# A change to a kernel

A Trainium2 kernel in raw Bass. Each change is traced through the code before it is run; then its result is given, and at the end why.

## The inputs

From the reference program:

~~~python
D_MODEL = 1024
BATCH = 1
SEQ = 2048
DEPTH = 1
CHUNK = 64
ROPE_THETA = 10000.0
EPS = 1e-6
NEG_INF = -1e30
ATT_HEAD_DIM = 64
ATT_WIDTH = D_MODEL // 2
ATT_HEADS = ATT_WIDTH // ATT_HEAD_DIM
ATT_KV_HEADS = ATT_HEADS // 4
ATT_GROUP = ATT_HEADS // ATT_KV_HEADS
KV_WIDTH = ATT_KV_HEADS * ATT_HEAD_DIM
WINDOW = 128
WINDOW_CHUNKS = WINDOW // CHUNK
WIN_KEYS = WINDOW_CHUNKS * CHUNK
HGRN_WIDTH = D_MODEL - ATT_WIDTH
HGRN_EXPAND = 128
HGRN_HEADS = HGRN_WIDTH // HGRN_EXPAND
HGRN_HEAD_K = HGRN_EXPAND
HGRN_HEAD_V = HGRN_WIDTH // HGRN_HEADS
D_MIX = ATT_WIDTH + HGRN_WIDTH
_IN_SIZES = (ATT_WIDTH, KV_WIDTH, KV_WIDTH, ATT_WIDTH,
             HGRN_WIDTH, HGRN_WIDTH, HGRN_WIDTH, HGRN_WIDTH)
P_IN = int(sum(_IN_SIZES))
SPLIT_POINTS = tuple(int(v) for v in np.cumsum(_IN_SIZES)[:-1])
kernel_name = "hybrid_swa_sink_hgrn2_block"
_drawn_inputs = setup_inputs
def setup_inputs(seed: int = 0) -> dict:
    key = jax.random.key(seed)
    ks = jax.random.split(key, 8)
    x = jax.random.normal(ks[0], (BATCH, SEQ, D_MODEL), jnp.float32)
    w_norm_pre = 1.0 + 0.01 * jax.random.normal(ks[1], (DEPTH, D_MODEL), jnp.float32)
    w_in = jax.random.normal(ks[2], (DEPTH, D_MODEL, P_IN), jnp.float32) * D_MODEL ** -0.5
    attn_sinks = 0.5 * jax.random.normal(ks[3], (DEPTH, ATT_HEADS), jnp.float32)
    hgrn_lb = 0.1 * jax.random.normal(ks[4], (DEPTH + 1, HGRN_WIDTH), jnp.float32)
    hgrn_norm = 1.0 + 0.01 * jax.random.normal(ks[5], (DEPTH, HGRN_HEAD_V), jnp.float32)
    w_out = jax.random.normal(ks[6], (DEPTH, D_MIX, D_MODEL), jnp.float32) * D_MIX ** -0.5
    w_norm_post = 1.0 + 0.01 * jax.random.normal(ks[7], (DEPTH, D_MODEL), jnp.float32)
    return {"x": x, "w_norm_pre": w_norm_pre, "w_in": w_in, "attn_sinks": attn_sinks,
            "hgrn_lb": hgrn_lb, "hgrn_norm": hgrn_norm, "w_out": w_out,
            "w_norm_post": w_norm_post}
def setup_inputs(seed=0):
    import zlib
    import numpy as np
    out = dict(_drawn_inputs(seed))
    spreads = {}
    factors = {'w_norm_pre': 3.397, 'attn_sinks': 64.0, 'hgrn_norm': 37.797, 'w_norm_post': 46.243}
    for name, (base, spread) in spreads.items():
        noise = np.random.default_rng([zlib.crc32(name.encode()), seed]).standard_normal(out[name].shape)
        drawn = base * np.exp(spread * noise) if base else spread * noise
        out[name] = __import__('jax').numpy.asarray(drawn.astype(out[name].dtype))
    for name, factor in factors.items():
        out[name] = (out[name] * factor).astype(out[name].dtype)
    return out
~~~

## The kernel

This version passes the check below. Parts that the changes do not touch are left out, as marked.

~~~python
import math
from contextlib import ExitStack
import numpy as np
import concourse.bass as bass
from concourse import mybir
FP32 = mybir.dt.float32
FP32R = mybir.dt.float32r
INT32 = mybir.dt.int32
ALU = mybir.AluOpType
ACT = mybir.ActivationFunctionType
AX = mybir.AxisListType
P = 128
SEQ, D_MODEL = 2048, 1024
N = 512
TILES = SEQ // N
KT = D_MODEL // P
CHUNK = 64
CHUNKS = N // CHUNK
PAIRS = N // P
HEADS = 4
QT = 4
EPS = 1e-6
NEG_INF = -1e30
SCALE = 0.125
ROPE_THETA = 10000.0
K_TILE, V_TILE = 0, 1
# ... lines 27 to 29 left out
WT = OUT0 + KT
ROPE_TILES = [K_TILE] + [Q0 + j for j in range(QT)]
RAW_SLOTS = 4
SPLIT_SLOT = [s for r in (4, 4, 4, 4, 4, 4, 4, 3, 3) for s in range(r)]
# ... lines 34 to 36 left out
XSQ = [s for s in range(PAIR0 + 3, OUT0) if (s - 1 - H0) % 4 != 0][:KT]
MIXA = {SCORES0 + CHUNKS + 3: (0, 1), SCORES0 + CHUNKS + 4: (2, 3)}
H_PARTS = {OUT0 + 1: (0, 1, 2), OUT0 + 2: (3, 4, 5), OUT0 + 3: (6, 7)}
XSUM = 2
def forget(h):
    return H0 + 4 * h
def query(h):
    return H0 + 4 * h + 1
def value(h):
    return H0 + 4 * h + 2
def gate(h):
    return H0 + 4 * h + 3
def before(w, slot):
    return next(v for v in range(w - 1, w - WT - 1, -1) if slot[v % WT] == slot[w])
def split_at(s):
    return [w for w in (s + 2, s + 3) if w - s == (2 if w % WT in (0, 1, 2, 31, 32, 33) else 3)]
def splits(t, s):
    return [t * WT + w for w in split_at(s) if t * WT + w < FRESH]
LATE = 6
FRESH = WT + LATE
DVE_LOW = range(H0 + 8, WT)
FIRST_SPLIT = 2
FIRST_SQUARES = (0, 2, 4, 6, 1, 3)
FIRST_POOL = 3
Y_POOL = (0, 2)
class Count:
    def __init__(self, sem, per_tile):
        self.sem, self.per_tile = sem, per_tile
    def start(self, engine):
        engine.sem_inc(self.sem, self.per_tile)
    def after(self, tile, i):
        assert -self.per_tile <= i < self.per_tile
        return tile * self.per_tile + (self.per_tile + i + 1)
def hybrid_block(nc, x, x_rows, weights, cos, sin, vectors, w_post, squares, out, kept):
    ctx = ExitStack()
    with ctx:
        def sb(name, shape, dt=FP32):
            return ctx.enter_context(nc.sbuf_tensor(name, [P] + shape, dt))
        def sem(name):
            return ctx.enter_context(nc.semaphore(name))
# ... lines 77 to 85 left out
        v_t = sb("v_t", [CHUNK + N])
        cos_t, sin_t = sb("cos_t", [N]), sb("sin_t", [N])
        f_a, f_b, f_c, f_d = (sb(f"f_{c}", [N]) for c in "abcd")
        g_a, g_b = sb("g_a", [N]), sb("g_b", [N])
        q_mid, k_mid = sb("q_mid", [N]), sb("k_mid", [N])
# ... lines 91 to 117 left out
        s_stats = sb("s_stats", [5, 4])
        top, s_max, s_sum, s_inv, sink_d = (s_stats[:, i, :] for i in range(5))
        o_sq, o_scale = v_r, v_r
        o_sq_hi, o_sq_lo = mix_hi[:, KT - 1, :], mix_lo[:, KT - 1, :]
        pair_state = h_mix[:, :].rearrange("p (q n) -> p q n", q=PAIRS)
        y_stats = sb("y_stats", [16])
        y_sq, y_bias, y_scale = y_stats[:, 0:8], y_stats[:, 8:12], y_stats[:, 12:16]
        eps = sb("eps", [1])
        bank = [ctx.enter_context(nc.psum_tensor(f"bank{i}", [P, N], FP32)) for i in range(8)]
        score_b, probs_b, att_b, tok_b, pair_b = bank[3:]
        def acc(w):
            return bank[w % 3]
        y_bank = (score_b, bank[2], bank[0], bank[1]), (probs_b, att_b, tok_b, pair_b)
        x_quarter = [sem(f"x_quarter{k}") for k in range(0, KT, 2)]
        tables_loaded = sem("tables_loaded")
        w_loaded = [sem(f"w_loaded{i}") for i in range(RAW_SLOTS)]
        w_saved = [sem(f"w_saved{i}") for i in range(max(SPLIT_SLOT) + 1)]
        w_ready = [sem(f"w_ready{i}") for i in range(max(SPLIT_SLOT) + 1)]
        swapped = [sem(f"swapped{i}") for i in range(2)]
        res_loaded = sem("res_loaded")
        stored = [sem(f"stored{i}") for i in range(2)]
        def count(name, per_tile):
            return Count(sem(name), per_tile)
        tile_done = count("tile_done", WT - 2)
        x_summed, y_done = count("x_summed", 1), count("y_done", 8)
        scored, turned, weighed = (count(n, CHUNKS) for n in ("scored", "turned", "weighed"))
        k_turned, v_turned, a_done, u_done = (count(n, HEADS) for n in ("k_turned", "v_turned", "a_done", "u_done"))
        o_done, o_summed = count("o_done", HEADS), count("o_summed", HEADS)
        hi_split = count("hi_split", WT)
        gate_ln, gate_sig = (count(n, QT + HEADS) for n in ("gate_ln", "gate_sig"))
        f_ln, f_sig, f_log, f_exp = (count(n, HEADS) for n in ("f_ln", "f_sig", "f_log", "f_exp"))
        p_exp, p_turned = count("p_exp", CHUNKS), count("p_turned", CHUNKS)
        k_ready, v_ready, o_squared, o_rstd = (count(n, HEADS) for n in ("k_ready", "v_ready", "o_squared", "o_rstd"))
        mixa_hi, mixh_hi = count("mixa_hi", QT), count("mixh_hi", HEADS)
        x_squared, h_hi_done = count("x_squared", KT), count("h_hi_done", KT)
        y_squared, x_rstd, y_rstd = count("y_squared", 8), count("x_rstd", 1), count("y_rstd", 4)
        act_step = count("act_step", 2 * (QT + HEADS) + 2 * HEADS + HEADS + 1 + 4)
        tile_read = count("tile_read", OUT0)
        roped = count("roped", len(ROPE_TILES))
        gate_arg = count("gate_arg", QT + HEADS)
        f_gate, f_scan = count("f_gate", HEADS), count("f_scan", HEADS)
        a_masked, state_done, o_gated, head_mixed = (count(n, HEADS) for n in ("a_masked", "state_done", "o_gated", "head_mixed"))
        m_sub, p_inv, gated = (count(n, CHUNKS) for n in ("m_sub", "p_inv", "gated"))
        h_lo_done = count("h_lo_done", KT)
        gate_done = count("gate_done", QT + HEADS)
        f_arg, f_d_scaled = count("f_arg", HEADS), count("f_d_scaled", HEADS)
        y_read, y_biased, finished = count("y_read", 8), count("y_biased", 1), count("finished", 8 - len(Y_POOL))
        dve_step = count("dve_step", 1 + len(ROPE_TILES) + CHUNKS * 4 + 1 + HEADS * 8)
        dve_setup, lb_step = sem("dve_setup"), sem("lb_step")
        act_setup, sum_step, vec_loaded = sem("act_setup"), sem("sum_step"), sem("vec_loaded")
        lo_split = count("lo_split", WT)
        k_mid_done, o_low = count("k_mid_done", HEADS), count("o_low", HEADS)
        p_normed = count("p_normed", CHUNKS)
        mixa_lo, mixh_lo = count("mixa_lo", QT), count("mixh_lo", HEADS)
        x_added = count("x_added", KT - 1)
        y_scaled, finished_pool = count("y_scaled", 2), count("finished_pool", 2)
        pool_sum = sem("pool_sum")
        def loaded(sems, uses, tile, i, n=1):
            return (sems, tile * (16 * n * uses) + 16 * n * (i + 1))
        def wait_raw(engine, i):
            engine.wait_ge(w_loaded[i % RAW_SLOTS], 16 * (i // RAW_SLOTS + 1))
        def uses(slot, start, end):
            return sum(SPLIT_SLOT[i % WT] == slot for i in range(start, end))
        def wait_saved(engine, i):
            slot = SPLIT_SLOT[i % WT]
            engine.wait_ge(w_saved[slot], 32 * uses(slot, LATE, min(i, FRESH)))
        def wait_slot(engine, tile, w):
            v = before(w, SPLIT_SLOT)
            if v % WT in (OUT0 + 3, WT - 1):
                engine.wait_ge(y_done.sem, y_done.after(tile, (3 if v % WT == OUT0 + 3 else 7) - (8 if v < 0 else 0)))
            else:
                place = v % WT - (v % WT > OUT0 + 3)
                engine.wait_ge(tile_done.sem, tile_done.after(tile, place - (tile_done.per_tile if v < 0 else 0)))
        def wait_split(engine, tile, w):
            slot, i = SPLIT_SLOT[w], tile * WT + w
            if i < FRESH:
                engine.wait_ge(lo_split.sem, lo_split.after(tile, w))
            else:
                engine.wait_ge(w_ready[slot], 32 * uses(slot, FRESH, i + 1))
        def chunk(c, n=1):
            return slice(c * CHUNK, (c + n) * CHUNK)
        def by_pair(ap):
            return ap.rearrange("p (q n) -> p q n", q=PAIRS)
        def pair(p):
            return slice(p * P, (p + 1) * P)
        block = ctx.enter_context(nc.Block())
        @block.sync
        def _(sp):
            def load_x(tile, k):
                if k == 0:
                    sp.wait_ge(h_lo_done.sem, h_lo_done.after(tile - 1, -1))
                    sp.wait_ge(x_squared.sem, x_squared.after(tile - 1, -1))
                    sp.wait_ge(finished.sem, finished.after(tile - 2, -1))
                    sp.wait_ge(finished_pool.sem, finished_pool.after(tile - 2, -1))
                sp.dma_start(x_in[:, k:k + 2, :],
                             x[bass.ts(tile, P), k * N:(k + 2) * N].rearrange("p (k n) -> p k n", n=N)).then_inc(x_quarter[k // 2], 16)
            def load_raw(i):
                if i >= RAW_SLOTS:
                    sp.wait_ge(lo_split.sem, lo_split.after(0, 0) + i - RAW_SLOTS)
                w, slot = i % WT, i % RAW_SLOTS
                sp.dma_start(w_raw[:, slot, :, :],
                             weights[w * P:(w + 1) * P, :].rearrange("p (k m) -> p k m", k=KT)).then_inc(w_loaded[slot], 16)
            def save_split(i):
                w, slot = i % WT, SPLIT_SLOT[i % WT]
                sp.wait_ge(lo_split.sem, lo_split.after(0, 0) + i)
                for part, rows in ((w_hi, kept[0]), (w_lo, kept[1])):
                    sp.dma_start(rows[w * P:(w + 1) * P, :].rearrange("p (k m) -> p k m", k=KT),
                                 part[:, slot, :, :].bitcast(FP32)).then_inc(w_saved[slot], 16)
            def load_split(tile, w):
                slot = SPLIT_SLOT[w]
                wait_slot(sp, tile, w)
                wait_saved(sp, tile * WT + w)
                for part, rows in ((w_hi, kept[0]), (w_lo, kept[1])):
                    sp.dma_start(part[:, slot, :, :].bitcast(FP32),
                                 rows[w * P:(w + 1) * P, :].rearrange("p (k m) -> p k m", k=KT)).then_inc(w_ready[slot], 16)
            def load_tables(t):
                sp.wait_ge(roped.sem, roped.after(t - 1, -1))
                sp.dma_start(cos_t[:, :], cos[bass.ts(t, P), :]).then_inc(tables_loaded, 16)
                sp.dma_start(sin_t[:, :], sin[bass.ts(t, P), :]).then_inc(tables_loaded, 16)
            def load_residual(t, half):
                k = half * KT // 2
                if t + 1 < TILES:
                    sp.wait_ge(h_lo_done.sem, h_lo_done.after(t + 1, k + KT // 2 - 1))
                else:
                    sp.wait_ge(h_lo_done.sem, h_lo_done.after(t, -1))
                    sp.wait_ge(x_squared.sem, x_squared.after(t, -1))
                    sp.wait_ge(finished.sem, finished.after(t - 1, -1))
                    sp.wait_ge(finished_pool.sem, finished_pool.after(t - 1, -1))
                sp.dma_start(x_in[:, k:k + KT // 2, :].rearrange("p (b h) n -> p b (h n)", h=2),
                             x_rows[bass.ds(t * N + half * 2 * P, 2 * P), :].rearrange("(b p) f -> p b f", p=P)).then_inc(res_loaded, 16)
# ... lines 248 to 273 left out
        def _(pe):
            for c in (tile_done, x_summed, y_done, scored, turned, weighed, k_turned, v_turned, a_done, u_done, o_done, o_summed):
                c.start(pe)
            def sum_x(tile):
                pe.wait_ge(y_read.sem, y_read.after(tile, -4))
                pe.wait_ge(x_added.sem, x_added.after(tile, KT - 2))
                pe.matmul(probs_b[:, :], ones, x_acc[:, :], start=True, stop=True).then_inc(x_summed.sem, 1)
            def products(w, m, last):
                k, part = m // 3, m % 3
                s = SPLIT_SLOT[w]
                stationary, moving = ((w_hi, h_hi), (w_lo, h_hi), (w_hi, h_lo))[part]
                mm = pe.matmul(acc(w)[:, :], stationary[:, s, k, :], moving[:, k, :],
                               start=(m == 0), stop=(m == 3 * KT - 1), skip_group_check=True)
                if last:
                    mm.then_inc(tile_done.sem, 1)
            def out_product(half, k, b, part):
                w = OUT0 + 4 * half + k // 2
                mix, weight = ((mix_hi, w_hi), (mix_lo, w_hi), (mix_hi, w_lo))[part]
                mm = pe.matmul(y_bank[half][b][:, :], mix[:, k, b * P:(b + 1) * P],
                               weight[:, SPLIT_SLOT[w], (k % 2) * 4:(k % 2) * 4 + 4, :].rearrange("p a m -> p (a m)"),
                               start=(k == 0 and part == 0), stop=(k == KT - 1 and part == 2), skip_group_check=True)
                if k == KT - 1 and part == 2:
                    mm.then_inc(y_done.sem, 1)
                return mm
            def scores(t, c):
                if c == 0:
                    pe.wait_ge(roped.sem, roped.after(t, QT))
                    pe.wait_ge(y_read.sem, y_read.after(t, -1))
                else:
                    pe.wait_ge(m_sub.sem, m_sub.after(t, c - 1))
                for b in range(4):
                    g, hp = b // 2, b % 2
                    mm = pe.matmul(score_b[:, pair(b)], queries[:, hp, c, :, :].rearrange("p j n -> p (j n)"),
                                   k_t[:, g, chunk(c, 2)], start=True, stop=True)
                mm.then_inc(scored.sem, 1)
            def turn(t, c):
                pe.wait_ge(gated.sem, gated.after(t, c - 1))
                pe.transpose(att_b[:, 2 * P:3 * P], v_t[:, chunk(c, 2)], ident)
                pe.wait_ge(p_normed.sem, p_normed.after(t, c))
                for b in range(4):
                    mm = pe.transpose(probs_b[:, pair(b)], probs[:, c % 2, b, :], ident)
                mm.then_inc(turned.sem, 1)
            def weigh(t, c):
                pe.wait_ge(p_turned.sem, p_turned.after(t, c))
                for g in range(2):
                    mm = pe.matmul(att_b[64 * g:64 * g + 64, 0:2 * P], v_tok[:, 64 * g:64 * g + 64],
                                   probs_t[:, 2 * P * g:2 * P * (g + 1)], start=True, stop=True)
                mm.then_inc(weighed.sem, 1)
            def head_turn(t, h):
                pe.wait_ge(k_mid_done.sem, k_mid_done.after(t, h))
                pe.wait_ge(o_rstd.sem, o_rstd.after(t, h - 1))
                for p in range(PAIRS):
                    mm = pe.transpose(tok_b[:, pair(p)], k_mid[:, pair(p)], ident)
                mm.then_inc(k_turned.sem, 1)
                pe.wait_ge(tile_read.sem, tile_read.after(t, value(h)))
                pe.wait_ge(o_gated.sem, o_gated.after(t, h - 1))
                for p in range(PAIRS):
                    mm = pe.transpose(pair_b[:, pair(p)], v_r[:, pair(p)], ident)
                mm.then_inc(v_turned.sem, 1)
            def head_products(t, h):
                pe.wait_ge(v_ready.sem, v_ready.after(t, h))
                for p in range(PAIRS):
                    mm = pe.matmul(pair_b[:, pair(p)], k_mid[:, pair(p)], q_mid[:, pair(p)], start=True, stop=True)
                mm.then_inc(a_done.sem, 1)
                pe.wait_ge(k_ready.sem, k_ready.after(t, h))
                for p in range(PAIRS):
                    mm = pe.matmul(tok_b[:, pair(p)], kv_tok[:, 0, pair(p)], kv_tok[:, 1, pair(p)], start=True, stop=True)
                mm.then_inc(u_done.sem, 1)
            def head_out(t, h):
                pe.wait_ge(a_masked.sem, a_masked.after(t, h))
                pe.wait_ge(state_done.sem, state_done.after(t, h))
                for p in range(PAIRS):
                    pe.matmul(pair_b[:, pair(p)], kv_tok[:, 1, pair(p)], a_t[:, pair(p)],
                              start=True, stop=False, skip_group_check=True)
                    mm = pe.matmul(pair_b[:, pair(p)], read_state[:, p, :], q_mid[:, pair(p)],
                                   start=False, stop=True, skip_group_check=True)
                mm.then_inc(o_done.sem, 1)
            def head_sum(t, h):
                pe.wait_ge(o_low.sem, o_low.after(t, h))
                pe.matmul(tok_b[:, :], ones_r[:, :], o_sq_hi, start=True, stop=False, skip_group_check=True)
                pe.matmul(tok_b[:, :], ones_r[:, :], o_sq_lo, start=False, stop=True,
                          skip_group_check=True).then_inc(o_summed.sem, 1)
# ... lines 356 to 379 left out
            for t in range(TILES):
                for w in range(OUT0):
# ... lines 382 to 384 left out
                    else:
                        pe.wait_ge(tile_read.sem, tile_read.after(t, w - 3))
                    for m in range(3 * KT):
                        if w == 0 and m % 3 == 0:
# ... lines 389 to 394 left out
                for i, (k, b) in enumerate(order):
                    for part in range(3):
# ... lines 397 to 399 left out
                        if part == 0 and k == 0 and b:
                            pe.wait_ge(tile_read.sem, tile_read.after(t, OUT0 - 4 + b))
                        if part == 0 and i % 8 == 0 and k == KT - 2:
                            pe.wait_ge(mixh_lo.sem, mixh_lo.after(t, HEADS - 2))
                        mm = out_product(0, k, b, part)
                    if i % 8 == 7:
                        mm.then_inc(tile_done.sem, 1)
                pe.wait_ge(mixh_lo.sem, mixh_lo.after(t, HEADS - 1))
                for b in range(4):
                    for part in range(3):
                        mm = out_product(0, KT - 1, b, part)
                for w in range(4):
                    wait_split(pe, t, OUT0 + 4 + w)
                    for b in range(4):
                        for k in (2 * w, 2 * w + 1):
                            for part in range(3):
                                mm = out_product(1, k, b, part)
                    if w < 3:
                        mm.then_inc(tile_done.sem, 1)
        @block.scalar
        def _(act):
            for c in (hi_split, gate_ln, gate_sig, f_ln, f_sig, f_log, f_exp, p_exp, p_turned, k_ready, v_ready,
                      o_squared, o_rstd, mixa_hi, mixh_hi, x_squared, h_hi_done, y_squared, x_rstd, y_rstd, act_step):
                c.start(act)
            act.dma_start(vec[:, :], vectors).then_inc(vec_loaded, 16)
            act.preload_act_table_set("natural_log_exp_and_others")
            for i in range(2):
                act.dma_start(sq_in[:, i, :], squares[:, i * P:(i + 1) * P]).then_inc(stored[1], 16)
            links = [0]
            def then(tile, instruction):
                instruction.then_inc(act_step.sem, 1)
                act.wait_ge(act_step.sem, act_step.after(tile, links[0]))
                links[0] += 1
            def split_hi(i):
                tile, w = divmod(i, WT)
                wait_slot(act, tile, w)
                wait_saved(act, i)
                wait_raw(act, i)
                act.activation(w_hi[:, SPLIT_SLOT[w], :, :], w_raw[:, i % RAW_SLOTS, :, :], ACT.Copy).then_inc(hi_split.sem, 1)
            def log1p_exp(tile, src, dst):
                then(tile, act.activation(dst, src, ACT.Abs))
                then(tile, act.activation(dst, dst, ACT.Exp, scale=-1.0))
                return act.activation(dst, dst, ACT.Ln, bias=1.0)
            def gate_first(t, i):
                act.wait_ge(tile_read.sem, tile_read.after(t, Z0 + i if i < QT else gate(i - QT)))
                act.wait_ge(gate_done.sem, gate_done.after(t, i - 1))
                log1p_exp(t, g_b[:, :], g_a[:, :]).then_inc(gate_ln.sem, 1)
            def gate_second(t, i):
                act.wait_ge(gate_arg.sem, gate_arg.after(t, i))
                act.activation(g_a[:, :], g_a[:, :], ACT.Exp).then_inc(gate_sig.sem, 1)
            def exp_scores(t, c):
                act.wait_ge(m_sub.sem, m_sub.after(t, c))
                act.activation(sink_d[:, :], sink_d[:, :], ACT.Exp, scale=SCALE)
                act.activation(probs[:, c % 2, :, :], probs[:, c % 2, :, :], ACT.Exp, scale=SCALE).then_inc(p_exp.sem, 1)
            def rstd(tile, src, dst, width, bias=eps[:, :]):
                then(tile, act.activation(dst, src, ACT.Ln, scale=1.0 / width, bias=bias))
                return act.activation(dst, dst, ACT.Exp, scale=-0.5)
            def square_x(tile, k):
                act.wait_ge(x_quarter[k // 2], 16 * (tile + 1))
                if k:
                    act.wait_ge(x_added.sem, x_added.after(tile, k - 2))
                dst = x_acc if k == 0 else x_sq
                act.activation(dst[:, :], x_in[:, k, :], ACT.Square).then_inc(x_squared.sem, 1)
            def round_h(tile, k):
                act.activation(h_hi[:, k, :], x_in[:, k, :], ACT.Copy, scale=w_pre[:, k:k + 1]).then_inc(h_hi_done.sem, 1)
            def square_y(t, half, b):
                i = 4 * half + b
                act.wait_ge(y_done.sem, y_done.after(t, i))
                act.wait_ge(y_squared.sem, y_squared.after(t, i - 1))
                act.activation(f_c[:, :], y_bank[half][b][:, :], ACT.Square, accum_out=y_sq[:, i:i + 1]).then_inc(y_squared.sem, 1)
            split_hi(0)
            act.wait_ge(vec_loaded, 16)
# ... lines 472 to 478 left out
            for i, k in enumerate(FIRST_SQUARES):
                steps = KT - i if i == len(FIRST_SQUARES) - 1 else 1
                act.activation(q_gate[:, k, :], x_in[:, k, :], ACT.Square).then_inc(x_squared.sem, steps)
            for h in range(2):
                act.dma_start(w_post_t[:, h, :], w_post[:, h * N:(h + 1) * N]).then_inc(stored[0], 16)
            act.wait_ge(dve_setup, 2)
            act.activation(lb_e[:, :], lb_e[:, :], ACT.Exp).then_inc(act_setup, 1)
            for t in range(TILES):
                links[0] = 0
                for s in range(WT):
                    c = s - SCORES0
                    h, kind = divmod(s - 1 - H0, 4) if H0 < s <= OUT0 else (0, None)
                    z = s - 1 - Z0 if 0 <= s - 1 - Z0 < QT else None
                    if s == XSUM:
                        act.wait_ge(x_summed.sem, x_summed.after(t, 0))
                        rstd(t, probs_b[:, :], x_scale[:, :], D_MODEL).then_inc(x_rstd.sem, 1)
                    for k in H_PARTS.get(s, ()) if t + 1 < TILES else ():
                        round_h(t + 1, k)
                    if s == K_TILE + 1:
                        for i in splits(t, s):
                            split_hi(i)
                    if s - 1 in ROPE_TILES:
                        r = ROPE_TILES.index(s - 1)
                        src, dst = ((f_a, f_b), (f_c, f_d))[r % 2]
                        act.wait_ge(tile_read.sem, tile_read.after(t, s - 1))
                        for b in range(4):
                            act.dma_start(dst[32 * b:32 * b + 32, :],
                                          src[32 * (b ^ 1):32 * (b ^ 1) + 32, :]).then_inc(swapped[r % 2], 16)
                    if z is not None:
                        gate_first(t, z)
                    if kind == 0:
                        act.wait_ge(tile_read.sem, tile_read.after(t, forget(h)))
                        log1p_exp(t, f_b[:, :], f_a[:, :]).then_inc(f_ln.sem, 1)
                    if kind == 1:
                        act.wait_ge(f_scan.sem, f_scan.after(t, h))
                        act.activation(f_b[:, :], f_c[:, :], ACT.Exp, scale=-1.0)
                        act.activation(to_mid[:, h % 2, :], g_mid[:, :], ACT.Exp)
                        act.activation(to_end[:, h % 2, :], by_pair(f_c[:, :])[:, :, P - 1], ACT.Exp)
                        act.activation(f_d[:, :], f_c[:, :], ACT.Exp).then_inc(f_exp.sem, 1)
                    if kind == 3:
                        gate_first(t, QT + h)
                    if 1 <= c <= CHUNKS:
                        act.wait_ge(turned.sem, turned.after(t, c - 1))
                        act.activation(v_tok[:, :], att_b[:, 2 * P:3 * P], ACT.Copy)
                        act.activation(probs_t[:, :], probs_b[:, :], ACT.Copy).then_inc(p_turned.sem, 1)
                    if 0 <= c < 3:
                        exp_scores(t, c)
                    if z is not None:
                        gate_second(t, z)
                    if kind == 0:
                        act.wait_ge(f_arg.sem, f_arg.after(t, h))
                        act.activation(f_a[:, :], f_a[:, :], ACT.Exp).then_inc(f_sig.sem, 1)
                    if kind == 3:
                        gate_second(t, QT + h)
                    for head in range(HEADS):
                        if s == gate(head) + 4:
                            act.wait_ge(head_mixed.sem, head_mixed.after(t, head))
                            act.activation(mix_hi[:, QT + head, :], h_mix[:, :], ACT.Copy).then_inc(mixh_hi.sem, 1)
                    for i in splits(t, s) if s != K_TILE + 1 else ():
                        split_hi(i)
                    if 3 <= c < CHUNKS:
                        exp_scores(t, c)
                    if kind == 0:
                        act.wait_ge(f_gate.sem, f_gate.after(t, h))
                        act.activation(f_b[:, :], f_b[:, :], ACT.Ln).then_inc(f_log.sem, 1)
                    for head in range(HEADS):
                        if s == gate(head):
                            act.wait_ge(k_turned.sem, k_turned.after(t, head))
                            act.activation(kv_tok[:, 0, :], tok_b[:, :], ACT.Copy).then_inc(k_ready.sem, 1)
                            act.wait_ge(v_turned.sem, v_turned.after(t, head))
                            act.activation(kv_tok[:, 1, :], pair_b[:, :], ACT.Copy).then_inc(v_ready.sem, 1)
                        if s == gate(head) + 2:
                            act.wait_ge(o_done.sem, o_done.after(t, head))
# ... lines 552 to 556 left out
                    for j in MIXA.get(s, ()):
                        act.wait_ge(gated.sem, gated.after(t, CHUNKS - 1))
                        act.activation(mix_hi[:, j, :], q_gate[:, QT + j, :], ACT.Copy).then_inc(mixa_hi.sem, 1)
                    if s in XSQ and t + 1 < TILES:
                        square_x(t + 1, XSQ.index(s))
                    if s == OUT0 + 4:
                        for b in range(4):
# ... lines 564 to 579 left out
        def _(dve):
            for c in (tile_read, roped, gate_arg, f_gate, f_scan, a_masked, state_done, o_gated,
                      head_mixed, m_sub, p_inv, gated, gate_done, f_arg, f_d_scaled, h_lo_done, y_read, y_biased, finished, dve_step):
                c.start(dve)
            links = [0]
            def then(tile, instruction):
                instruction.then_inc(dve_step.sem, 1)
                dve.wait_ge(dve_step.sem, dve_step.after(tile, links[0]))
                links[0] += 1
            def low_h(tile, k):
                dve.wait_ge(h_hi_done.sem, h_hi_done.after(tile, k))
                dve.scalar_tensor_tensor(h_lo[:, k, :], x_in[:, k, :], w_pre[:, k:k + 1], h_hi[:, k, :],
                                         ALU.mult, ALU.subtract).then_inc(h_lo_done.sem, 1)
            def split_lo(i):
                dve.wait_ge(hi_split.sem, hi_split.after(0, 0) + i)
                if i in (DVE_LOW.start, DVE_LOW.stop):
                    dve.wait_ge(lo_split.sem, lo_split.after(0, 0) + i - 1)
                s = SPLIT_SLOT[i % WT]
                dve.tensor_tensor(w_lo[:, s, :, :], w_raw[:, i % RAW_SLOTS, :, :], w_hi[:, s, :, :], ALU.subtract).then_inc(lo_split.sem, 1)
            dve.memset(ones, 1.0)
# ... lines 600 to 607 left out
            dve.memset(first_mask[:, CHUNK:P], 0.0)
            dve.wait_ge(hi_split.sem, hi_split.after(0, 0))
            dve.tensor_tensor(w_lo[:, 0, :, :], w_raw[:, 0, :, :], w_hi[:, 0, :, :], ALU.subtract).then_inc(lo_split.sem, 1)
            dve.wait_ge(vec_loaded, 16)
# ... lines 612 to 621 left out
            for i, k in enumerate(terms):
                dve.wait_ge(sum_step, len(own) + i)
                if i:
                    dve.wait_ge(x_squared.sem, x_squared.after(0, FIRST_POOL + i - 1))
                dve.tensor_tensor(x_acc[:, :], x_acc[:, :] if i else q_gate[:, own[0], :], q_gate[:, k, :],
                                  ALU.add).then_inc(sum_step, 1)
            dve.wait_ge(sum_step, len(own) + len(terms))
            dve.wait_ge(pool_sum, FIRST_POOL - 1)
            dve.tensor_tensor(x_acc[:, :], x_acc[:, :], x_sq[:, :], ALU.add).then_inc(x_added.sem, x_added.per_tile)
            dve.wait_ge(act_setup, 1)
            dve.tensor_tensor(lb_m[:, :], lb_e[:, 0:HEADS], lb_e[:, HEADS:], ALU.add).then_inc(lb_step, 1)
            dve.wait_ge(lb_step, 2)
            dve.reciprocal(lb_m[:, :], lb_m[:, :]).then_inc(lb_step, 1)
            dve.wait_ge(lb_step, 3)
            dve.tensor_tensor(lb[:, :], lb_e[:, 0:HEADS], lb_m[:, :], ALU.mult).then_inc(lb_step, 1)
            dve.wait_ge(lb_step, 4)
            dve.tensor_scalar(lb_rest[:, :], lb[:, :], -1.0, 1.0, ALU.mult, ALU.add)
            dve.tensor_scalar(sink8[:, :], sink_in, 1.0 / SCALE, None, ALU.mult)
            dve.wait_ge(stored[1], 32)
            def per_chunk(ap):
                return ap.rearrange("p (c n) -> p c n", n=CHUNK)
            def rope_copy(t, r):
                w = ROPE_TILES[r]
                src = (f_a, f_c)[r % 2]
                dve.wait_ge(tile_done.sem, tile_done.after(t, w))
                dve.wait_ge(k_mid_done.sem, k_mid_done.after(t, -1))
                dve.wait_ge(roped.sem, roped.after(t, r - 2))
                dve.tensor_copy(src[:, :], acc(w)[:, :]).then_inc(tile_read.sem, 1)
            def rope_turn(t, r):
                a, b = ((f_a, f_b), (f_c, f_d))[r % 2]
                if r == 0:
                    dve.wait_ge(tables_loaded, t * 32 + 32)
                    dve.tensor_tensor(cos_t[:, :], cos_t[:, :], x_scale[:, :], ALU.mult)
                    then(t, dve.tensor_tensor(sin_t[:, :], sin_t[:, :], x_scale[:, :], ALU.mult))
                dve.wait_ge(*loaded(swapped[r % 2], (3, 2)[r % 2], t, r // 2, 4))
                dve.tensor_tensor(a[:, :], a[:, :], cos_t[:, :], ALU.mult)
                then(t, dve.tensor_tensor(b[:, :], b[:, :], sin_t[:, :], ALU.mult))
                if r == 0:
                    for g in range(2):
                        rows = slice(64 * g, 64 * g + 64)
                        last = dve.tensor_tensor(k_t[rows, g, CHUNK:], a[rows, :], b[rows, :], ALU.add)
                else:
                    dve.wait_ge(stored[0], t * 32 + 32)
                    last = dve.tensor_tensor(queries[:, (r - 1) // 2, :, (r - 1) % 2, :], per_chunk(a[:, :]),
                                             per_chunk(b[:, :]), ALU.add)
                last.then_inc(roped.sem, 1)
            def gate_scale(t, w, i):
                dve.wait_ge(tile_done.sem, tile_done.after(t, w))
                dve.wait_ge(gate_done.sem, gate_done.after(t, i - 1))
                dve.tensor_tensor(g_b[:, :], acc(w)[:, :], x_scale[:, :], ALU.mult).then_inc(tile_read.sem, 1)
            def gate_first(t, i):
                dve.wait_ge(gate_ln.sem, gate_ln.after(t, i))
                dve.scalar_tensor_tensor(g_a[:, :], g_b[:, :], 0.0, g_a[:, :], ALU.min, ALU.subtract).then_inc(gate_arg.sem, 1)
            def gate_second(t, i, dst):
                dve.wait_ge(gate_sig.sem, gate_sig.after(t, i))
                if i < QT:
                    dve.tensor_tensor(dst, g_b[:, :], g_a[:, :], ALU.mult).then_inc(gate_done.sem, 1)
                else:
                    dve.scalar_tensor_tensor(dst, g_b[:, :], w_head, g_a[:, :], ALU.mult, ALU.mult).then_inc(gate_done.sem, 1)
            def mask_head(t, h):
                dve.wait_ge(a_done.sem, a_done.after(t, h))
                dve.tensor_scalar(read_state[:, 0, :], carry[:, h, :], to_mid[:, h % 2, 0:1], None, ALU.mult)
                dve.copy_predicated(by_pair(a_t[:, :]), causal.unsqueeze(1).broadcast_to([P, PAIRS, P]),
                                    by_pair(pair_b[:, :])).then_inc(a_masked.sem, 1)
# ... lines 686 to 699 left out
            def gate_head(t, h):
                dve.wait_ge(gate_done.sem, gate_done.after(t, QT + h))
                dve.wait_ge(o_squared.sem, o_squared.after(t, h))
                dve.tensor_tensor(h_mix[:, :], pair_b[:, :], z_r[:, :], ALU.mult).then_inc(o_gated.sem, 1)
            def mix_head(t, h):
                dve.wait_ge(o_rstd.sem, o_rstd.after(t, h))
                dve.wait_ge(o_gated.sem, o_gated.after(t, h))
                dve.tensor_tensor(h_mix[:, :], h_mix[:, :], o_scale[:, :], ALU.mult).then_inc(head_mixed.sem, 1)
            def softmax_first(t, c):
                pr = probs[:, c % 2, :, :]
                src = score_b[:, :].rearrange("p (b m) -> p b m", b=4)
                dve.wait_ge(scored.sem, scored.after(t, c))
                if c == 0:
                    then(t, dve.tensor_tensor(pr, src, first_mask[:, :].unsqueeze(1).broadcast_to([P, 4, P]), ALU.add))
                    src = pr
                then(t, dve.reduce_max(top[:, :], src, axis=AX.X))
                then(t, dve.tensor_tensor(s_max[:, :], top[:, :], sink8[:, :], ALU.max))
                dve.tensor_tensor(sink_d[:, :], sink8[:, :], s_max[:, :], ALU.subtract)
                dve.tensor_tensor(pr, src, s_max[:, :].unsqueeze(2).broadcast_to([P, 4, P]), ALU.subtract).then_inc(m_sub.sem, 1)
                if c == 0:
                    dve.memset(first_mask[:, 0:CHUNK], 0.0)
            def softmax_sums(t, c):
                dve.wait_ge(p_exp.sem, p_exp.after(t, c))
                dve.wait_ge(p_normed.sem, p_normed.after(t, c - 1))
                then(t, dve.reduce_sum(s_sum[:, :], probs[:, c % 2, :, :], axis=AX.X))
                then(t, dve.tensor_tensor(s_sum[:, :], s_sum[:, :], sink_d[:, :], ALU.add))
                dve.reciprocal(s_inv[:, :], s_sum[:, :]).then_inc(p_inv.sem, 1)
            def copy_y(t, half, b):
                dve.wait_ge(y_squared.sem, y_squared.after(t, 4 * half + b))
                dve.tensor_tensor(q_gate[:, 2 * b + half, :], y_bank[half][b][:, :], w_post_t[:, half, :], ALU.mult).then_inc(y_read.sem, 1)
            for t in range(TILES):
                links[0] = 0
                for s in range(WT):
                    c = s - SCORES0
                    h_of, kind = divmod(s - 1 - H0, 4) if H0 < s <= OUT0 else (0, None)
                    if 0 <= s - 1 - Z0 < QT:
                        gate_scale(t, s - 1, s - 1 - Z0)
                    if kind == 3:
                        gate_scale(t, gate(h_of), QT + h_of)
                    if kind == 0:
                        dve.wait_ge(tile_done.sem, tile_done.after(t, forget(h_of)))
                        dve.wait_ge(k_mid_done.sem, k_mid_done.after(t, h_of - 1))
                        dve.wait_ge(roped.sem, roped.after(t, QT))
                        dve.tensor_tensor(f_b[:, :], acc(forget(h_of))[:, :], x_scale[:, :], ALU.mult).then_inc(tile_read.sem, 1)
                    if s - 1 in ROPE_TILES:
                        rope_copy(t, ROPE_TILES.index(s - 1))
                    if s - 1 == V_TILE:
                        dve.wait_ge(tile_done.sem, tile_done.after(t, V_TILE))
                        dve.wait_ge(x_rstd.sem, x_rstd.after(t, 0))
                        dve.tensor_tensor(v_t[:, CHUNK:], acc(V_TILE)[:, :], x_scale[:, :], ALU.mult).then_inc(tile_read.sem, 1)
                    for h in range(HEADS):
                        if s == gate(h) + 3:
                            gate_head(t, h)
                        if s == gate(h) + 4:
                            mix_head(t, h)
                            if h == HEADS - 1:
                                dve.wait_ge(mixh_hi.sem, mixh_hi.after(t, h))
                                dve.tensor_tensor(mix_lo[:, KT - 1, :], h_mix[:, :], mix_hi[:, KT - 1, :], ALU.subtract).then_inc(mixh_lo.sem, 1)
                    if kind == 2:
                        dve.wait_ge(tile_done.sem, tile_done.after(t, query(h_of)))
                        dve.wait_ge(o_done.sem, o_done.after(t, h_of - 1))
                        dve.wait_ge(f_d_scaled.sem, f_d_scaled.after(t, h_of))
                        dve.tensor_tensor(q_mid[:, :], acc(query(h_of))[:, :], f_d[:, :], ALU.mult).then_inc(tile_read.sem, 1)
                        dve.wait_ge(head_mixed.sem, head_mixed.after(t, h_of - 1))
                        dve.wait_ge(tile_done.sem, tile_done.after(t, value(h_of)))
                        dve.tensor_tensor(v_r[:, :], acc(value(h_of))[:, :], x_scale[:, :], ALU.mult).then_inc(tile_read.sem, 1)
                        then(t, dve.tensor_tensor(to_next[:, :], to_end[:, h_of % 2, 0:PAIRS - 1], to_mid[:, h_of % 2, 1:], ALU.mult))
                    for k in H_PARTS.get(s, ()) if t + 1 < TILES else ():
                        low_h(t + 1, k)
                    if s - 2 in ROPE_TILES:
                        rope_turn(t, ROPE_TILES.index(s - 2))
                    if 0 <= c < CHUNKS:
                        softmax_first(t, c)
                    if 0 <= s - 1 - Z0 < QT:
                        gate_first(t, s - 1 - Z0)
                    if kind == 0:
                        dve.wait_ge(f_ln.sem, f_ln.after(t, h_of))
                        dve.scalar_tensor_tensor(f_a[:, :], f_b[:, :], 0.0, f_a[:, :], ALU.min, ALU.subtract).then_inc(f_arg.sem, 1)
                    if kind == 1:
                        dve.wait_ge(f_exp.sem, f_exp.after(t, h_of))
                        dve.tensor_tensor(f_d[:, :], f_d[:, :], x_scale[:, :], ALU.mult).then_inc(f_d_scaled.sem, 1)
                    if kind == 3:
                        gate_first(t, QT + h_of)
                        mask_head(t, h_of)
                        carry_head(t, h_of)
                    if 0 <= c < 3:
                        softmax_sums(t, c)
                    if 0 <= s - 1 - Z0 < QT:
                        dve.wait_ge(stored[1], t * 48 + 32)
                        gate_second(t, s - 1 - Z0, q_gate[:, s - 1 - Z0 + QT, :])
                    if kind == 0:
                        dve.wait_ge(f_sig.sem, f_sig.after(t, h_of))
                        then(t, dve.tensor_scalar(f_b[:, :], f_a[:, :], lb_rest[:, h_of:h_of + 1], lb[:, h_of:h_of + 1],
                                                  ALU.mult, ALU.add))
                        dve.tensor_scalar(f_a[:, :], f_b[:, :], -1.0, 1.0, ALU.mult, ALU.add).then_inc(f_gate.sem, 1)
                    if kind == 3:
                        gate_second(t, QT + h_of, z_r[:, :])
# ... lines 797 to 808 left out
                    if kind == 0:
                        dve.wait_ge(f_log.sem, f_log.after(t, h_of))
                        then(t, dve.tensor_tensor_scan(f_c[:, :], reset[:, :], f_b[:, :], 0.0, ALU.mult, ALU.add))
                        then(t, dve.tensor_copy(g_mid[:, :], by_pair(f_c[:, :])[:, :, CHUNK - 1]))
                        dve.tensor_tensor(by_pair(f_c[:, :]), by_pair(f_c[:, :]), g_mid[:, :].unsqueeze(2).broadcast_to([P, PAIRS, P]),
                                          ALU.subtract).then_inc(f_scan.sem, 1)
                    for i in splits(t, s):
# ... lines 816 to 832 left out
        def _(pool):
            for c in (lo_split, k_mid_done, o_low, p_normed, mixa_lo, mixh_lo, x_added,
                      y_scaled, finished_pool):
                c.start(pool)
            def split_lo(i):
                pool.wait_ge(hi_split.sem, hi_split.after(0, 0) + i)
                if i in (DVE_LOW.start, DVE_LOW.stop):
                    pool.wait_ge(lo_split.sem, lo_split.after(0, 0) + i - 1)
                s = SPLIT_SLOT[i % WT]
                pool.tensor_tensor(w_lo[:, s, :, :], w_raw[:, i % RAW_SLOTS, :, :], w_hi[:, s, :, :], ALU.subtract).then_inc(lo_split.sem, 1)
            def norm_probs(t, c):
                pr = probs[:, c % 2, :, :]
                pool.wait_ge(p_inv.sem, p_inv.after(t, c))
                pool.tensor_tensor(pr, pr, s_inv[:, :].unsqueeze(2).broadcast_to([P, 4, P]), ALU.mult).then_inc(p_normed.sem, 1)
            def add_x(tile, k):
                pool.wait_ge(x_squared.sem, x_squared.after(tile, k))
                pool.wait_ge(x_added.sem, x_added.after(tile, k - 2))
                pool.tensor_tensor(x_acc[:, :], x_acc[:, :], x_sq[:, :], ALU.add).then_inc(x_added.sem, 1)
# ... lines 851 to 858 left out
            for t in range(TILES):
                for s in range(WT):
# ... lines 861 to 882 left out
                    if kind == 1:
                        pool.wait_ge(f_exp.sem, f_exp.after(t, h_of))
                        pool.wait_ge(a_done.sem, a_done.after(t, h_of - 1))
                        pool.tensor_tensor(k_mid[:, :], f_a[:, :], f_b[:, :], ALU.mult).then_inc(k_mid_done.sem, 1)
                pool.wait_ge(y_read.sem, y_read.after(t, 3))
                pool.wait_ge(res_loaded, t * 32 + 32)
# ... lines 889 to 907 left out
def rope_tables():
    half = 32
    inv = np.float32(ROPE_THETA) ** (-np.arange(half, dtype=np.float32) / np.float32(half))
    angle = inv[:, None] * np.arange(SEQ, dtype=np.float32)[None, :]
    cos, sin = np.cos(angle), np.sin(angle)
    cos, sin = np.concatenate([cos] * 4, axis=0), np.concatenate([-sin, sin, -sin, sin], axis=0)
    tiled = lambda a: np.ascontiguousarray(a.reshape(P, TILES, N).transpose(1, 0, 2).reshape(TILES * P, N), dtype=np.float32)
    return tiled(cos), tiled(sin)
def kernel(x, w_norm_pre, w_in, attn_sinks, hgrn_lb, hgrn_norm, w_out, w_norm_post):
# ... lines 917 to 934 left out
    aps = [nc.dram_tensor(name, a.shape, FP32, kind="ExternalInput").ap() for name, a in arrays.items()]
    out = nc.dram_tensor("out", (SEQ, D_MODEL), FP32, kind="ExternalOutput").ap()
    kept = [nc.dram_tensor(f"kept_{part}", (WT * P, KT * P), FP32, kind="Internal").ap() for part in ("hi", "lo")]
# ... lines 938 to 941 left out
~~~

## The check

Each version is built for the chip and then run in the instruction-level simulator with its race detector on. The run must end, and the outputs must be finite and agree with the reference within bounds. A version can fail by a data race, a semaphore race, a deadlock, NaN or inf, wrong values, a read of memory that it has not written, or a refusal by the build. The simulator fills memory that was never written with NaN and refuses most reads of bytes that still belong to an earlier tile.

## Change 1, to the kernel above

~~~diff
--- before.py
+++ after.py
@@ -133,7 +133,6 @@
         w_loaded = [sem(f"w_loaded{i}") for i in range(RAW_SLOTS)]
         w_saved = [sem(f"w_saved{i}") for i in range(max(SPLIT_SLOT) + 1)]
         w_ready = [sem(f"w_ready{i}") for i in range(max(SPLIT_SLOT) + 1)]
-        swapped = [sem(f"swapped{i}") for i in range(2)]
         res_loaded = sem("res_loaded")
         stored = [sem(f"stored{i}") for i in range(2)]
         def count(name, per_tile):
@@ -143,7 +142,7 @@
         scored, turned, weighed = (count(n, CHUNKS) for n in ("scored", "turned", "weighed"))
         k_turned, v_turned, a_done, u_done = (count(n, HEADS) for n in ("k_turned", "v_turned", "a_done", "u_done"))
         o_done, o_summed = count("o_done", HEADS), count("o_summed", HEADS)
-        hi_split = count("hi_split", WT)
+        hi_split, swapped = count("hi_split", WT), count("swapped", len(ROPE_TILES))
         gate_ln, gate_sig = (count(n, QT + HEADS) for n in ("gate_ln", "gate_sig"))
         f_ln, f_sig, f_log, f_exp = (count(n, HEADS) for n in ("f_ln", "f_sig", "f_log", "f_exp"))
         p_exp, p_turned = count("p_exp", CHUNKS), count("p_turned", CHUNKS)
@@ -418,7 +417,7 @@
                         mm.then_inc(tile_done.sem, 1)
         @block.scalar
         def _(act):
-            for c in (hi_split, gate_ln, gate_sig, f_ln, f_sig, f_log, f_exp, p_exp, p_turned, k_ready, v_ready,
+            for c in (hi_split, swapped, gate_ln, gate_sig, f_ln, f_sig, f_log, f_exp, p_exp, p_turned, k_ready, v_ready,
                       o_squared, o_rstd, mixa_hi, mixh_hi, x_squared, h_hi_done, y_squared, x_rstd, y_rstd, act_step):
                 c.start(act)
             act.dma_start(vec[:, :], vectors).then_inc(vec_loaded, 16)
@@ -499,11 +498,13 @@
                             split_hi(i)
                     if s - 1 in ROPE_TILES:
                         r = ROPE_TILES.index(s - 1)
-                        src, dst = ((f_a, f_b), (f_c, f_d))[r % 2]
-                        act.wait_ge(tile_read.sem, tile_read.after(t, s - 1))
+                        dst = (f_b, f_d)[r % 2]
+                        act.wait_ge(tile_done.sem, tile_done.after(t, s - 1))
+                        act.wait_ge(roped.sem, roped.after(t, r - 2))
+                        act.wait_ge(k_mid_done.sem, k_mid_done.after(t, -1))
                         for b in range(4):
-                            act.dma_start(dst[32 * b:32 * b + 32, :],
-                                          src[32 * (b ^ 1):32 * (b ^ 1) + 32, :]).then_inc(swapped[r % 2], 16)
+                            copy = act.activation(dst[32 * b:32 * b + 32, :], acc(s - 1)[32 * (b ^ 1):32 * (b ^ 1) + 32, :], ACT.Copy)
+                        copy.then_inc(swapped.sem, 1)
                     if z is not None:
                         gate_first(t, z)
                     if kind == 0:
@@ -640,21 +641,15 @@
             dve.wait_ge(stored[1], 32)
             def per_chunk(ap):
                 return ap.rearrange("p (c n) -> p c n", n=CHUNK)
-            def rope_copy(t, r):
-                w = ROPE_TILES[r]
-                src = (f_a, f_c)[r % 2]
-                dve.wait_ge(tile_done.sem, tile_done.after(t, w))
-                dve.wait_ge(k_mid_done.sem, k_mid_done.after(t, -1))
-                dve.wait_ge(roped.sem, roped.after(t, r - 2))
-                dve.tensor_copy(src[:, :], acc(w)[:, :]).then_inc(tile_read.sem, 1)
             def rope_turn(t, r):
                 a, b = ((f_a, f_b), (f_c, f_d))[r % 2]
                 if r == 0:
                     dve.wait_ge(tables_loaded, t * 32 + 32)
                     dve.tensor_tensor(cos_t[:, :], cos_t[:, :], x_scale[:, :], ALU.mult)
                     then(t, dve.tensor_tensor(sin_t[:, :], sin_t[:, :], x_scale[:, :], ALU.mult))
-                dve.wait_ge(*loaded(swapped[r % 2], (3, 2)[r % 2], t, r // 2, 4))
-                dve.tensor_tensor(a[:, :], a[:, :], cos_t[:, :], ALU.mult)
+                dve.wait_ge(swapped.sem, swapped.after(t, r))
+                dve.wait_ge(k_mid_done.sem, k_mid_done.after(t, -1))
+                dve.tensor_tensor(a[:, :], acc(ROPE_TILES[r])[:, :], cos_t[:, :], ALU.mult).then_inc(tile_read.sem, 1)
                 then(t, dve.tensor_tensor(b[:, :], b[:, :], sin_t[:, :], ALU.mult))
                 if r == 0:
                     for g in range(2):
@@ -741,8 +736,6 @@
                         dve.wait_ge(k_mid_done.sem, k_mid_done.after(t, h_of - 1))
                         dve.wait_ge(roped.sem, roped.after(t, QT))
                         dve.tensor_tensor(f_b[:, :], acc(forget(h_of))[:, :], x_scale[:, :], ALU.mult).then_inc(tile_read.sem, 1)
-                    if s - 1 in ROPE_TILES:
-                        rope_copy(t, ROPE_TILES.index(s - 1))
                     if s - 1 == V_TILE:
                         dve.wait_ge(tile_done.sem, tile_done.after(t, V_TILE))
                         dve.wait_ge(x_rstd.sem, x_rstd.after(t, 0))
~~~

### Trace

1. The diff in order.
 - The two-semaphore list `swapped` goes.
 - `swapped` becomes a `Count` of 5 per tile (`len(ROPE_TILES)`), started on the scalar engine.
 - ACT, at `s - 1 in ROPE_TILES`: four DMAs from f_a/f_c into f_b/f_d become four ACT copies of 32 partitions from `acc(s - 1)` (PSUM bank 0, 1 or 2) into f_b/f_d. They wait on tile_done, roped and k_mid_done, and the last one increments `swapped`.
 - `rope_copy` goes from DVE, with its waits on tile_done, k_mid_done and roped and its `tile_read` increment.
 - `rope_turn` now waits on `swapped` and k_mid_done, reads `acc(ROPE_TILES[r])` directly, writes a, and increments `tile_read`.
 - The call of `rope_copy` at `s - 1 in ROPE_TILES` goes. `rope_turn` stays at `s - 2 in ROPE_TILES`.

2. Constants. `SPLIT_SLOT` has 7*4 + 2*3 = 34 entries, indexed by `i % WT`, so WT = 34. With `WT = OUT0 + KT`, OUT0 = 26. Four heads of four tiles give H0 = 10. K and V are 0 and 1, and the four Q and four Z tiles fill 2 to 9. Their start lines are left out. The places of K (0) and V (1) are printed, so an argument on those two needs nothing more.

3. Start of `swapped`. `c.start(act)` adds 5, as for every other Count. `swapped.after(0, 0)` = 0 + 5 + 0 + 1 = 6, which is met by the start plus the first copy. `swapped.after(0, 4)` = 10. The increments come from ACT in the order r = 0 to 4, and the sites `s = w + 1` rise with r. The numbers agree, so the new count closes.

4. Are the four ACT copies legal? The source is `acc(s - 1)[32 * (b ^ 1):...]`, the destination `dst[32 * b:...]`, 32 partitions each with starts at 0/32/64/96, fp32, PSUM to SBUF. ScalarE may read PSUM and write SBUF. The Trainium skill's PSUM page gives no rule against output partitions that differ from the input's. The permutation 0<->1, 2<->3 is the one the DMAs made. Only the last copy increments; the skill calls the ScalarE queue strict FIFO. This is a small remaining risk, and no fault is established.

5. Do the copies overwrite a live f_b or f_d? For r = 0, f_b was last read by Pool's `k_mid` product: `act.wait_ge(k_mid_done.sem, k_mid_done.after(t, -1))` covers it. For r = 2, f_b was read by the r = 0 addition: `roped.after(t, 0)` covers it. For r = 1, f_d was last read in DVE's `q_mid` product, which increments tile_read; PE waits on tile reads before later products, and ACT waits on `tile_done` of the current tile. That chain closes for f_d.

6. DVE's write of f_a and f_c. At r = 0 the product into f_a follows the wait on k_mid_done, and Pool was f_a's reader. At r = 1, f_c was last written by ACT in `square_y`; the `swapped` wait puts DVE after later ACT work. At r = 2 the previous use of f_a is by DVE itself, followed by a `then` wait on b's product. These close.

7. Do ACT and DVE collide in the bank of a rope tile? ACT reads `acc(w)` after tile_done. DVE waits on `swapped.after(t, r)` before reading the same bank, so the two reads are ordered.

8. Who frees the bank for PE? PE uses `acc(w)` = bank[w % 3] and in the else branch waits on `tile_read.after(t, w - 3)`. `tile_read` has 26 per tile, and position i means "i + 1 reads have completed". It names tile i only if DVE performs its reads in tile order. Question: does the order survive the move from s = w + 1 to s = w + 2?

9. DVE loop by hand, t = 0, start value 26.
 - s = 0: no read.
 - s = 1: formerly `rope_copy` of tile 0 raised it to 27. Now nothing.
 - s = 2: the text order within a trip is first `if s - 1 == V_TILE:`, whose product reads `acc(V_TILE)` (bank 1) and increments to 27. Only later comes `if s - 2 in ROPE_TILES: rope_turn(t, 0)`, which reads bank 0 and increments to 28.

 The order is therefore tile 1, then tile 0. The value `tile_read.after(0, 0)` = 26 + 0 + 1 = 27 is reached by V's read, with tile 0 unread.

10. PE at w = 3, t = 0: the wait is `tile_read.after(0, 0)` = 27. It passes as soon as V's read completes. PE then issues `products(3, 0, ...)` with `start=True` into `acc(3)` = bank[0], which still holds the K tile. DVE meanwhile is still due to wait on `tables_loaded`, scale cos and sin, wait through `then`, wait on `swapped`, and only then read `acc(0)`, bank 0.

11. Does another wait hold PE back? `wait_split` for w = 3 at t = 0 asks for lo_split of weight 3. Its split_hi stands at s = 0 (`split_at(0)` gives 2 and 3), and weight 3 lies outside DVE_LOW, so that chain does not pass through `rope_turn(0)`. `scores` waits on `roped.after(t, QT)`, but needs all five rope tiles and so cannot stand before w = 3 without blocking its own inputs. `sum_x` waits on y_read of the previous tile and on x_added, neither after `rope_turn(0)`. Lines 382 to 384 and 389 to 394 are left out; the printed else branch is the only printed reuse guard for the accumulator bank. In the other direction, `rope_turn` has no wait that requires PE to hold off. Nothing printed orders the write against the read.

12. Is ACT's read of bank 0 ordered before tile 3? V's read waits on `x_rstd.after(t, 0)`, which ACT issues at s = XSUM = 2, after the s = 1 copies. That read is covered; the DVE read is not.

13. The last rope tile has a similar inversion where a Z tile follows it: `gate_scale` at s - 1 runs near the top of the trip, before `rope_turn` at s - 2. A tile two banks back can then be counted as read too early. In the middle, consecutive Q tiles merely come a trip later, and since V and K together bring the count to two before the first Q read, their positions agree.

14. Does the later read deadlock? PE at w = 4 needs two reads: V and K, needing only tiles 0 and 1, so both arrive. At w = 5 the third read, of the first Q tile if Q0 = 2, comes at s = 4 and needs its own `swapped`, issued at s = 3 from tile 2. ACT's `gate_first` may wait for the delayed rope read, but that rope's copy is earlier on ACT. No cycle appears.

15. Weighing. The inversion of V and K in `tile_read` is fixed by program order and recurs in each of the four tiles. PE's tile 3 write and DVE's tile 0 read share bank 0 with no ordering edge. The PSUM page warns that a TensorE write together with a VectorE read of one bank and quadrant is a collision, and a late read would also see overwritten sums. The race detector should meet this before any output comparison. The forecast is a data race on bank 0 between PE's products for tile 3 and the K-tile product in `rope_turn`.

Verdict before the run: it fails with a data race (chance of passing: 4 in 100).

### Result

The version failed with a data race.

~~~text
PsumBankConflict: PSUM bank conflict (core 0): DVE READ(bank0) and the earlier PE WRITE(bank0) both use PSUM bank 0, partitions 0-31, and nothing orders them: the earlier instruction is PE instruction #88 and engine DVE is only synchronized with PE instructions through #53.
Prior Instruction I-799 :  PE Matmult out=[dt.float32@bank0_set:[[512, 128], [1, 512]]] in=[dt.float32r@h_hi_set+1536:[[4096, 128], [1, 512]], dt.float32r@w_lo_set+3456:[[4096, 128], [1, 128]]] start_tensor_calc=False stop_tensor_calc=False tile_size=(128, 128) tile_position=(0, 0) 
Current Instruction I-7039 : DVE TensorTensor wait:S[k_mid_done]>=4 out=[dt.float32@f_a_set:[[512, 128], [1, 512]]] in=[dt.float32@bank0_set:[[512, 128], [1, 512]], dt.float32@cos_t_set:[[512, 128], [1, 512]]] op=AluOpType.mult  update:S[tile_read]++1
~~~

## Trying a fix

Steps 9 and 10 found it: I-7039 is the K product into `f_a`; PE #88 belongs to tile 3, since `w_lo+3456` is slot 3, k 3. Step 13's inversion, likely tile 5 against Z tile 6, needs the same cure: `rope_turn` first in its trip, with its own `x_rstd` wait.

~~~diff
--- before.py
+++ after.py
@@ -646,4 +646,5 @@
                 if r == 0:
                     dve.wait_ge(tables_loaded, t * 32 + 32)
+                    dve.wait_ge(x_rstd.sem, x_rstd.after(t, 0))
                     dve.tensor_tensor(cos_t[:, :], cos_t[:, :], x_scale[:, :], ALU.mult)
                     then(t, dve.tensor_tensor(sin_t[:, :], sin_t[:, :], x_scale[:, :], ALU.mult))
@@ -728,4 +729,6 @@
                     c = s - SCORES0
                     h_of, kind = divmod(s - 1 - H0, 4) if H0 < s <= OUT0 else (0, None)
+                    if s - 2 in ROPE_TILES:
+                        rope_turn(t, ROPE_TILES.index(s - 2))
                     if 0 <= s - 1 - Z0 < QT:
                         gate_scale(t, s - 1, s - 1 - Z0)
@@ -760,6 +763,4 @@
                     for k in H_PARTS.get(s, ()) if t + 1 < TILES else ():
                         low_h(t + 1, k)
-                    if s - 2 in ROPE_TILES:
-                        rope_turn(t, ROPE_TILES.index(s - 2))
                     if 0 <= c < CHUNKS:
                         softmax_first(t, c)
~~~

K is now read before V, and the last Q before the first Z, so each `tile_read` position names its tile again; the totals stay 26. The `swapped` wait before each read also covers ACT's copies. The new `x_rstd` wait replaces the order that V's read gave `x_scale`. PE's tile 3 now needs the tables, whose load stands in left-out lines, so a deadlock there is a small risk, as is a hidden hazard on `f_a` to `f_d`. A pass is likely. Chance of passing: 85 in 100.

The patched version passed the check.

The run confirms the moved `rope_turn` together with the `x_rstd` wait; neither hunk ran alone, and the patched version was not run on a chip. The patch cures the fault and keeps the change. V's read now also waits for the tables and comes after the K product; it already followed the K copies through `x_rstd`, as step 12 says. Its own `x_rstd` wait is now redundant. "the last Q before the first Z" rests on places in left-out lines.

## Why change 1 failed

`tile_read` counts reads without naming them, so DVE must perform the reads in tile order; that rule comes from the code's count. Before the change, `rope_copy` at s = 1 put K's read ahead of V's.

A chip would be harmed too. By the code, `start=(m == 0)` overwrites the K sums; the Trainium skill's PSUM page makes a concurrent TensorE write and VectorE read of one bank and quadrant a hardware error.

The trace in hindsight. The forecast was right. Steps 9 and 10 decided it.

Step 6 does not say which `then` it means in "followed by a `then` wait on b's product": the one of r = 0 precedes the addition which reads f_a, and only the one of r = 1 follows it. ACT's `roped.after(t, r - 2)` before `swapped` orders r = 2 as well.

Step 13 is false in "A tile two banks back", if Q0 = 2 and Z0 = 6: reading tile 6 counts for tile 5, one tile back, in bank 2. That second inversion was not run alone; the patched version lacks it through the same move.

Steps 2, 13 and 14 infer the Q and Z places, and step 11 the place of `scores`, from left-out lines. The pass settles step 4's doubt for the build and the simulator only.

To carry over. When a change moves a read that increments a shared count past another such read, list all increments of that count in program order and check that the first n of them include the read of the buffer that the waiter for n is about to overwrite.
